# A change to a kernel

A Trainium2 kernel in Tile. Each change is traced through the code before it is run; then its result is given, and at the end why.

## The inputs

From the reference program:

~~~python
D_MODEL = 1024
BATCH = 1
SEQ = 1024
DEPTH = 1
GRID_W = 64
CTX_LEN = 256
N_DIR = 2
DN_HEADS = 4
DN_HEAD_DIM = 128
DN_WIDTH = DN_HEADS * DN_HEAD_DIM
DN_CHUNK = 64
SHORT_CONV = 3
S5_WIDTH = 512
S5_GROUP = 16
S5_GROUPS = S5_WIDTH // S5_GROUP
S5_STATE = 64
D_FF = 2816
FFN_CONV = 3
N_BRANCH = 2
N_MOD = 6
RMS_EPS = 1e-6
L2_EPS = 1e-6
IN_SIZES = (DN_WIDTH, DN_WIDTH, DN_WIDTH, DN_WIDTH, N_DIR * DN_HEADS, N_DIR * DN_HEADS, S5_WIDTH, D_MODEL, D_MODEL)
IN_COLS = 4 * DN_WIDTH + 2 * N_DIR * DN_HEADS + S5_WIDTH + N_BRANCH * D_MODEL
kernel_name = "hybrid_gdn_s5_convffn_block"
~~~

The reference program's inputs, by name, type and shape:

~~~text
x: float32 [1, 1024, 1024]
c: float32 [1, 1024]
ctx: float32 [1, 256, 1024]
c_ctx: float32 [1024]
w_ada: float32 [1, 1024, 6144]
b_ada: float32 [1, 6144]
norm1_w: float32 [1, 1024]
w_in: float32 [1, 1024, 4624]
dn_conv_w: float32 [1, 3, 1536]
dn_a_log: float32 [1, 2, 4]
dn_dt_bias: float32 [1, 2, 4]
dn_norm_w: float32 [1, 128]
w_a_out: float32 [1, 512, 1024]
s5_a_re: float32 [1, 2, 32, 64]
s5_a_im: float32 [1, 2, 32, 64]
s5_log_step: float32 [1, 2, 32]
s5_b_re: float32 [1, 2, 32, 64, 16]
s5_b_im: float32 [1, 2, 32, 64, 16]
s5_c_re: float32 [1, 2, 32, 16, 64]
s5_c_im: float32 [1, 2, 32, 16, 64]
s5_d: float32 [1, 512]
w_glu: float32 [1, 512, 1024]
b_glu: float32 [1, 1024]
w_b_out: float32 [1, 512, 1024]
w_o: float32 [1, 1024, 1024]
norm2_w: float32 [1, 1024]
w_up: float32 [1, 1024, 5632]
ffn_conv_w: float32 [1, 3, 3, 5632]
w_down: float32 [1, 2816, 1024]
norm_f_w: float32 [1024]
~~~

## The kernel

This version passes the check below. Parts that the changes do not touch are left out, as marked.

~~~python
from contextlib import ExitStack, nullcontext
from itertools import chain
import concourse.bass as bass
import concourse.tile as tile
from concourse import mybir
F32 = mybir.dt.float32
F32R = mybir.dt.float32r
F16 = mybir.dt.float16
BF16 = mybir.dt.bfloat16
AF = mybir.ActivationFunctionType
OP = mybir.AluOpType
PSUM = bass.MemoryType.PSUM
DRAM = bass.MemoryType.DRAM
D = 1024
T = 1024
TC = 256
TA = T + TC
KT = D // 128
NH = 4
NCH = TA // 128
NCX = TC // 128
FF = 2816
NFT = 2 * FF // 128
C_Q, C_K, C_V, C_Z, C_BA, C_U, C_G7, C_G8 = 0, 512, 1024, 1536, 2048, 2064, 2576, 3600
EPS = 1e-6
LATE_GATES = 4
TWO_PI_PARTS = (6.28125, 0.0019350051879882812, 3.019916050561733e-07)
def r32(ap):
    return ap.bitcast(F32)
class Banks:
    def __init__(self, pool, bufs):
        self.pool, self.bufs = pool, bufs
    def tile(self, shape, dt, tag, name):
        return self.pool.tile(shape, dt, tag=tag, name=name, bufs=self.bufs[tag])
class Zones:
    def __init__(self, where):
        self.where, self.pools = where, {}
    def tile(self, shape, dt, name, tag=None, bufs=1):
        return self.pools[self.where[tag or name]].tile(shape, dt, tag=tag or name, name=name, bufs=bufs)
DELTA_ZONES = {n: z for z, names in {
# ... lines 41 to 45 left out
class Kernel:
    def __init__(self, tc, ins, out, stack):
        self.tc, self.nc, self.ins, self.out, self.es = tc, tc.nc, ins, out, stack
        self.dbg = {}
        self.flip = 0
    def pool(self, name, bufs=1, **kw):
        return self.es.enter_context(self.tc.tile_pool(name=name, bufs=bufs, **kw))
    def tap(self, name, ap):
        if name in self.dbg:
            self.nc.sync.dma_start(self.dbg[name], ap)
    def copy(self, out, in_):
        self.flip ^= 1
        if self.flip:
            self.nc.scalar.copy(out, in_)
        else:
            self.nc.vector.tensor_copy(out, in_)
    def transpose(self, out, in_):
        k = in_.shape[0]
        self.nc.tensor.transpose(out, in_, self.ident[:k, :k])
    def rsqrt(self, pool, out, in_, mul, add, name):
        n = in_.shape[1]
        t = pool.tile([128, n], F32, name=name)
        self.nc.gpsimd.tensor_scalar(out=t, in0=in_, scalar1=mul, scalar2=add, op0=OP.mult, op1=OP.add)
        self.nc.gpsimd.tensor_tensor(out=out, in0=t, in1=self.mhalf[:, :n], op=OP.pow)
    def consts(self):
        nc = self.nc
        c = self.cpool = self.pool("const")
        cm = c.tile([128, 3, 128], F32, name="cm")
        nc.sync.dma_start(cm, self.ins["consts"][:, 0:3, :])
        self.ident, self.m_le, self.m_ge = (cm[:, i, :] for i in range(3))
        self.mhalf = c.tile([128, 64], F32, name="mhalf")
        nc.gpsimd.memset(self.mhalf, -0.5)
        self.ones = c.tile([128, 128], F32, name="ones")
        nc.vector.memset(self.ones, 1.0)
    def rows_to_cols(self, pool, ps, parts, name):
        nc = self.nc
        n = sum(p.shape[0] for p in parts)
        rows = pool.tile([128, 128], F32, name="rows")
        at = 0
# ... lines 85 to 87 left out
        tp = ps.tile([128, 512], F32, tag="tp", name="rc_ps")
        self.transpose(tp[:, :n], rows[:n, :])
        cols = self.cpool.tile([128, n], F32, name=name)
        nc.vector.tensor_copy(cols, tp[:, :n])
        return cols
    def startup(self, p, s5):
# ... lines 94 to 100 left out
        th = p.tile([128, 16], F32, name="th")
        nc.scalar.activation(th, colA[:, 0:16], AF.Tanh, scale=0.5)
        nc.vector.tensor_scalar(out=th, in0=th, scalar1=0.5, scalar2=0.5, op0=OP.mult, op1=OP.add)
        self.sT = self.cpool.tile([128, KT, 2], F32, name="sT")
        for r in range(2):
            nc.vector.tensor_mul(self.sT[:, :, r], th[:, r * 8:r * 8 + 8], colA[:, r * 8:r * 8 + 8])
        mods = [ps.tile([128, 512], F32, tag=("big" if i < 2 else "dl"), name="mods") for i in range(4)]
        xnT = p.tile([128, KT, TA], F32, name="xnT")
        ss = p.tile([128, NCH], F32, name="ss")
        rs = p.tile([128, NCH], F32, name="rs")
        next(s5)
        with self.tc.tile_pool(name="p0t", bufs=1, reuse_waits="tile") as tmp:
            todo = [(h, k) for h in range(2) for k in range(KT)]
            for i in range(NCH):
                src = ins["x"][0, i * 128:(i + 1) * 128, :] if i < 8 else ins["ctx"][0, (i - 8) * 128:(i - 7) * 128, :]
                xt = tmp.tile([128, D], F32, name="xt", bufs=4)
                nc.sync.dma_start(xt, src)
                sq = tmp.tile([128, D], BF16, name="sq")
# ... lines 119 to 121 left out
                for g in range(2):
                    tp = ps.tile([128, 4, 128], F32, tag="tp", name="xtp")
# ... lines 124 to 128 left out
                for h, k in todo[(8 * i) // 5:(8 * i + 8) // 5]:
                    wa = tmp.tile([128, D], F32, name="wa", bufs=5)
# ... lines 131 to 134 left out
        mcp = ps.tile([128, 16, 2], F32, tag="tp", name="mcp")
        for b in range(4):
            mrow = p.tile([2, 512], F32, name="mrow")
# ... lines 138 to 140 left out
        modc = p.tile([128, 16, 2], F32, name="modc")
        nc.vector.tensor_add(modc, mcp, colA[:, 24:40, None].to_broadcast([128, 16, 2]))
        am = p.tile([128, 8, 2], F32, name="am")
# ... lines 144 to 147 left out
    def modulate(self, p, xnT, am, modc):
        nc = self.nc
        self.hl = [None, None]
        for i in (1, 0):
            hp = self.es_hl[i].enter_context(self.tc.tile_pool(name="hl%d" % i, bufs=1, side="right", reuse_waits="tile"))
            self.hl[i] = [hp.tile([128, KT, 512], F32R, name="hl%d_%s" % (i, e)) for e in ("hi", "lo")]
        self.hc = [self.hcq.tile([128, KT, TC], F32R, tag="hcq", name="hc_" + e, bufs=2) for e in ("hi", "lo")]
# ... lines 155 to 162 left out
    def late_cols(self, p):
        ins = self.ins
        b_ada = ins["b_ada"].rearrange("o (r p) -> (o r) p", p=128)
        self.colB = self.rows_to_cols(p, self.ps, [
            ins["dn_conv_w"].rearrange("o t (r p) -> (o t r) p", p=128),
            ins["dn_norm_w"],
            ins["norm2_w"].rearrange("o (r p) -> (o r) p", p=128),
            b_ada[16:40, :],
            ins["b_glu"].rearrange("o (r p) -> (o r) p", p=128)], "colB")
        self.dnw = self.colB[:, 36:37]
    def w_tile(self, src, kt, eng=None, own=None):
        nc = self.nc
        m = src.shape[1]
        raw = self.wp.tile([128, KT, 128], F32, name="w_raw", bufs=2)
        nc.sync.dma_start(raw[:, :kt, :m], src.rearrange("(k p) m -> p k m", p=128))
        p, tag, bufs = own or (self.wp, "w", 2)
        hi = p.tile([128, KT, 128], F32R, tag=tag + "_hi", name="w_hi", bufs=bufs)
        lo = p.tile([128, KT, 128], F32R, tag=tag + "_lo", name="w_lo", bufs=bufs)
        self.rounded = nc.scalar.copy(hi[:, :kt, :m], raw[:, :kt, :m]).ins
        self.lowered = (eng or nc.gpsimd).tensor_sub(lo[:, :kt, :m], raw[:, :kt, :m], r32(hi[:, :kt, :m])).ins
        return hi, lo
    def gemm3(self, out, w, h, kt, m=128, sl=slice(None)):
        nc = self.nc
        n = 0
        for k in range(kt):
            for a, b in ((0, 0), (0, 1), (1, 0)):
                nc.tensor.matmul(out, lhsT=w[a][:, k, :m], rhs=h[b][k][:, sl] if isinstance(h[b], list) else h[b][:, k, sl], start=(n == 0), stop=(n == 3 * kt - 1))
                n += 1
    def proj(self, col, m=128, ctx=True, parts=3):
        w = self.w_tile(self.ins["w_in"][0, :, col:col + m], KT)
        units = [(self.hl[0], 512), (self.hl[1], 512)]
        if ctx:
            units.append((self.hc, 256))
        for i, (h, n) in enumerate(units[:parts]):
            ps = self.ps.tile([128, 512], F32, tag="big", name="pj")
            self.gemm3(ps[:m, :n], w, h, KT, m)
            yield i, ps[:m, :n]
    def cmul(self, e, outr, outi, ar, ai, br, bi, t):
        e1, e2 = e
        e1.tensor_mul(t[0], ar, br)
        e2.tensor_mul(t[1], ai, bi)
        e1.tensor_mul(t[2], ar, bi)
        e2.tensor_mul(t[3], ai, br)
        e1.tensor_sub(outr, t[0], t[1])
        e2.tensor_add(outi, t[2], t[3])
    def s5_setup(self, sp, tmp):
        nc, ins, ps = self.nc, self.ins, self.ps
        v = nc.vector
        G = 32
        car = tmp.tile([32, 2, 2, 64], F32, name="car")
        nc.sync.dma_start(car[:, 0], ins["s5_a_re"].rearrange("o r g n -> g (o r) n"))
        nc.sync.dma_start(car[:, 1], ins["s5_a_im"].rearrange("o r g n -> g (o r) n"))
        st = tmp.tile([128, G], F32, name="st")
        for r in range(2):
            nc.sync.dma_start(st[r * 64:(r + 1) * 64, :], ins["s5_log_step"][0, r:r + 1, :].to_broadcast([64, G]))
        ap = ps.tile([128, 512], F32, tag="dl", name="a_ps")
        for i in range(2):
            self.transpose(ap[:, i * G:(i + 1) * G], car[:, i].rearrange("g r n -> g (r n)"))
        a = tmp.tile([128, 2, G], F32, name="a")
        v.tensor_copy(a, ap[:, :2 * G].rearrange("p (i g) -> p i g", g=G))
        def t(name, *shape):
            return tmp.tile([128] + list(shape or (G,)), F32, name="s5" + name)
        def exp(x):
            k, r, q = t("ek"), t("er"), t("eq")
            b = tmp.tile([128, G], mybir.dt.int32, name="s5eb")
            v.tensor_scalar(out=x, in0=x, scalar1=-88.0, scalar2=88.0, op0=OP.max, op1=OP.min)
            v.tensor_scalar(out=k, in0=x, scalar1=1.4426950408889634, scalar2=12582912.0, op0=OP.mult, op1=OP.add)
            v.tensor_scalar_add(k, k, -12582912.0)
            v.scalar_tensor_tensor(out=r, in0=k, scalar=-0.693359375, in1=x, op0=OP.mult, op1=OP.add)
            v.scalar_tensor_tensor(out=r, in0=k, scalar=2.12194440e-4, in1=r, op0=OP.mult, op1=OP.add)
            horner(q, r, [1 / 40320.0, 1 / 5040.0, 1 / 720.0, 1 / 120.0, 1 / 24.0, 1 / 6.0, 0.5, 1.0])
            v.tensor_scalar(out=b, in0=k, scalar1=8388608.0, scalar2=1065353216.0, op0=OP.mult, op1=OP.add)
            v.scalar_tensor_tensor(out=x, in0=q, scalar=1.0, in1=b.bitcast(F32), op0=OP.add, op1=OP.mult)
        def horner(out, x, coef):
            v.tensor_scalar_mul(out, x, coef[0])
            for k in coef[1:]:
                v.scalar_tensor_tensor(out=out, in0=out, scalar=k, in1=x, op0=OP.add, op1=OP.mult)
# ... lines 240 to 244 left out
        def reduce(x):
            k = t("red")
            v.tensor_scalar(out=k, in0=x, scalar1=0.15915494309189535, scalar2=12582912.0, op0=OP.mult, op1=OP.add)
            v.tensor_scalar_add(k, k, -12582912.0)
            for c in TWO_PI_PARTS:
                v.scalar_tensor_tensor(out=x, in0=k, scalar=-c, in1=x, op0=OP.mult, op1=OP.add)
# ... lines 251 to 298 left out
        self.s5_rho = sp.tile([128, G], F32, name="s5_rho")
# ... lines 300 to 303 left out
        def ts(*shape):
            n = 1
            for d in shape:
                n *= d
            names = "abc"[:len(shape)]
            pat = "p (" + " ".join(names) + ") -> p " + " ".join(names)
            return [x[:, :n].rearrange(pat, **dict(zip(names, shape))) for x in scr]
        vv = (v, v)
        def bc(x, n):
            return x[:, :, None].to_broadcast([128, G, n])
# ... lines 314 to 318 left out
        cld = tmp.tile([128, 2, 4, 2, 64], F32, name="cld")
        bld = tmp.tile([32, 2, 2, 1024], F32, name="bld")
# ... lines 321 to 325 left out
        self.s5_d = sp.tile([16, G], F32, name="s5_d")
        nc.sync.dma_start(self.s5_d, ins["s5_d"].rearrange("o (g q) -> q (o g)", q=16))
        self.s5_msk = sp.tile([128, 192], F32, name="s5_msk")
        nc.sync.dma_start(self.s5_msk, ins["s5_reset"])
        bb = tmp.tile([128, 2, G, 16], F32, name="bb")
        for i in range(2):
            bp = ps.tile([128, 16, G], F32, tag="dl", name="b_ps")
# ... lines 333 to 335 left out
        self.s5_c = sp.tile([128, 2, G, 16], F32, name="s5_c")
        for i in range(2):
            cp = ps.tile([128, 4, 128], F32, tag="dl", name="c_ps")
# ... lines 339 to 343 left out
        self.s5_bb = sp.tile([128, 2, G, 16], F32, name="s5_bb")
# ... lines 345 to 358 left out
        self.s5_w = sp.tile([128, 2, G, 28], F32, name="s5_w")
# ... lines 360 to 364 left out
        self.s5_ph = sp.tile([128, 2, G, 8], F32, name="s5_ph")
        pg = tmp.tile([128, 2, G, 8], F32, name="pg")
# ... lines 367 to 371 left out
        self.s5_pg = sp.tile([128, 2, G, 8], F32, name="s5_pg")
        self.cmul(vv, self.s5_pg[:, 0], self.s5_pg[:, 1], pg[:, 0], pg[:, 1], bc(wr[:, 0], 8), bc(wi[:, 0], 8), ts(G, 8))
    def s5_half(self, p, hb, uc, ux, ysb):
# ... lines 375 to 378 left out
        t4 = [p.tile([128, 768], F32, name="s5t%d" % i) for i in range(4)]
        def outer(outr, outi, xr, xi, yr, yi, n, m, eng):
            t = [x[:, :4 * n * m].rearrange("p (g i q) -> p g i q", g=4, i=n) for x in t4]
            a, b = [x[:, :, :, None].to_broadcast([128, 4, n, m]) for x in (xr, xi)]
            c, d = [x[:, :, None, :].to_broadcast([128, 4, n, m]) for x in (yr, yi)]
            self.cmul(eng, outr, outi, a, b, c, d, t)
        vg = (v, g_)
        ph, pg, cc, bb, w = self.s5_ph, self.s5_pg, self.s5_c, self.s5_bb, self.s5_w
        hh = p.tile([128, 2, 4, 8, 16], F32, name="s5h")
        gg = p.tile([128, 2, 4, 8, 16], F32, tag="s5r", name="s5g", bufs=2)
        for out, x, y, first, second in ((hh, ph, cc, v.tensor_add, v.tensor_sub),
                                         (gg, pg, bb, v.tensor_sub, v.tensor_add)):
            t = [p.tile([128, 4, 8, 16], F32, name="s5o%d" % i) for i in range(2)]
# ... lines 392 to 399 left out
        tt = p.tile([128, 2, 768], F32, name="s5tt")
# ... lines 401 to 403 left out
        rho = p.tile([128, 4, 192], F32, name="s5rho")
        g_.tensor_tensor(rho, self.s5_msk[:, None, :].to_broadcast([128, 4, 192]),
                         self.s5_rho[:, gs, None].to_broadcast([128, 4, 192]), op=OP.mult)
        gt = p.tile([128, 2, 4, 128], F32, name="s5gt")
        for i in range(2):
            tp = ps.tile([128, 4, 128], F32, tag="tp", name="g_ps")
# ... lines 410 to 412 left out
        u = p.tile([128, 4, 192], F32, name="s5u")
        for k in range(2):
            tp = ps.tile([128, 512], F32, tag="tp", name="u_ps")
# ... lines 416 to 422 left out
        e_sb = p.tile([16, 4, 240], F32, tag="s5r", name="s5e", bufs=2)
        dd = p.tile([16, 4, 16], F32, name="s5dd")
        g_.tensor_tensor(dd, self.s5_d[:, gs, None].to_broadcast([16, 4, 16]),
                         self.ident[0:16, None, 0:16].to_broadcast([16, 4, 16]), op=OP.mult)
        ef = ps.tile([128, 512], F32, tag="dl", name="ef_ps")
        eb = ps.tile([128, 512], F32, tag="dl", name="eb_ps")
        for k in range(4):
            g = g0 + k
            for i in range(2):
                for rows, out, lo in ((slice(0, 64), ef, 0), (slice(64, 128), eb, 1)):
                    nc.tensor.matmul(out[0:16, k * 112:(k + 1) * 112], lhsT=bb[rows, i, g, :],
                                     rhs=hh[rows, i, k, lo:lo + 7, :].rearrange("p i q -> p (i q)"),
# ... lines 435 to 443 left out
        tm = p.tile([128, 4, 128], F32, name="s5tm")
# ... lines 445 to 448 left out
        for k in range(2):
            ks = slice(2 * k, 2 * k + 2)
            sp_ = []
            for i in range(2):
                s = ps.tile([128, 512], F32, tag="dl", name="s_ps")
# ... lines 454 to 464 left out
        zo = p.tile([128, 2, 770], F32, name="s5zo")
# ... lines 466 to 473 left out
        x = p.tile([128, 2, 4, 128], F32, tag="s5r", name="s5x", bufs=2)
# ... lines 475 to 483 left out
        yp = ps.tile([128, 4, 128], F32, tag="dl", name="y_ps")
# ... lines 485 to 492 left out
    def u_proj(self, p, u_d):
        for ct in range(4):
            for i, pj in self.proj(C_U + ct * 128):
                n = pj.shape[1]
                t = p.tile([128, 512], F32, tag="gth", name="ust", bufs=2)
                self.copy(t[:, :n], pj)
                self.nc.sync.dma_start(u_d[ct][:, i * 512:i * 512 + n], t[:, :n])
            yield
    def s5(self, p, u_d, y_d, up):
        nc, ps = self.nc, self.ps
        for ct in range(4):
            ut = p.tile([128, TA], F32, name="s5ut")
            nc.sync.dma_start(ut, u_d[ct])
            uc = p.tile([128, 8, 8, 16], F32, name="s5uc")
            ux = p.tile([32, 8, 8, 16], F32, name="s5ux")
            for k in range(2):
                for src, dst, n in ((ut[:, 0:T], uc, 128), (ut[:, T:TA], ux, 32)):
                    tp = ps.tile([128, 4, 128], F32, tag="tp", name="u1_ps")
# ... lines 511 to 514 left out
            ysb = p.tile([128, 8, 8, 16], F32, name="s5y")
            for h in range(2):
                self.s5_half(p, 2 * ct + h, uc, ux, ysb)
            yt = p.tile([128, 128, 8], F32, name="s5yt")
            for k in range(2):
                tp = ps.tile([128, 4, 128], F32, tag="tp", name="y1_ps")
# ... lines 521 to 526 left out
    def gates(self, p, g7_d, g8_d):
        nc = self.nc
        for col, dst in ((C_G8, g8_d), (C_G7, g7_d)):
            for ct in range(8):
                late = col == C_G7 and ct >= 8 - LATE_GATES
                for i, pj in self.proj(col + ct * 128, ctx=False, parts=1 if late else 2):
                    th = p.tile([128, 512], F32, tag="gth", name="gth", bufs=2)
                    nc.scalar.activation(th, pj, AF.Tanh, scale=0.5)
                    nc.sync.dma_start(dst[ct][:, i * 512:(i + 1) * 512], th)
    def late_gates(self, d, g7_d, banks, tags):
        nc = self.nc
        for ct in range(8 - LATE_GATES, 8):
            c0 = C_G7 + ct * 128
            w = self.w_tile(self.ins["w_in"][0, :, c0:c0 + 128], KT, nc.vector)
            pg = self.ps.tile([128, 512], F32, tag=banks[ct % 2], name="pg")
            self.gemm3(pg, w, self.hl[1], KT)
            th = d.tile([128, 512], F32, tag=tags[ct % 2], name="gth")
            nc.scalar.activation(th, pg, AF.Tanh, scale=0.5)
            nc.sync.dma_start(g7_d[ct][:, 512:], th)
    def z_proj(self, d, z_d, i, banks, tags):
        nc = self.nc
        for ct in range(4):
            c0 = C_Z + ct * 128
            w = self.w_tile(self.ins["w_in"][0, :, c0:c0 + 128], KT, (None, nc.vector)[i])
            pz = self.ps.tile([128, 512], F32, tag=banks[ct % 2], name="pz")
            self.gemm3(pz, w, self.hl[i], KT)
            th = d.tile([128, 512], F32, tag=tags[ct % len(tags)], name="zth")
            nc.scalar.activation(th, pz, AF.Tanh, scale=0.5)
            nc.vector.scalar_tensor_tensor(out=th, in0=th, scalar=1.0, in1=pz, op0=OP.add, op1=OP.mult)
            nc.sync.dma_start(z_d[ct][:, i * 512:(i + 1) * 512], th)
            yield
    def decay_setup(self, tmp):
# ... lines 559 to 561 left out
        bat = tmp.tile([16, TA], F32, name="bat")
        for i, pj in self.proj(C_BA, 16):
            self.copy(bat[:, i * 512:i * 512 + pj.shape[1]], pj)
        bp = ps.tile([128, NCH, 16], F32, tag="tp", name="ba_ps")
# ... lines 566 to 568 left out
        self.beta = p.tile([128, NCH, 8], F32, name="beta")
# ... lines 570 to 573 left out
        prm = tmp.tile([128, 2, 8], F32, name="dprm")
# ... lines 575 to 577 left out
        x = tmp.tile([128, NCH, 8], F32, name="dx")
        v.tensor_add(x, bp[:, :, 8:16], prm[:, 1, None, :].to_broadcast([128, NCH, 8]))
        e, s, y = (tmp.tile([128, NCH, 8], F32, name="d" + n) for n in "esy")
# ... lines 581 to 591 left out
        g = tmp.tile([128, NCH, 8], F32, name="dg")
        v.scalar_tensor_tensor(out=g, in0=x, scalar=-1.0, in1=prm[:, 0, None, :].to_broadcast([128, NCH, 8]),
                               op0=OP.mult, op1=OP.mult)
        self.g_hl = [p.tile([128, NCH, 8], F32R, name="dg_hi"), p.tile([128, NCH, 8], F32R, name="dg_lo")]
        v.tensor_copy(self.g_hl[0], g)
        v.tensor_sub(self.g_hl[1], g, r32(self.g_hl[0]))
        self.mr = [p.tile([128, 128], F32R, name="mgt_r"), p.tile([128, 128], F32R, name="mlt_r")]
        ms = tmp.tile([128, 2, 128], F32, name="dmask")
# ... lines 600 to 602 left out
        dp = ps.tile([128, 3, NCH, 8], F32, tag="tp", name="dec_ps")
        for r in range(2):
            hs = slice(4 * r, 4 * r + 4)
            for k, m in enumerate(((self.m_le, ms[:, 0], self.ones), (self.m_ge, ms[:, 1], self.ones))[r]):
                nc.tensor.matmul(dp[:, k, :, hs], lhsT=m, rhs=g[:, :, hs], start=True, stop=True)
        self.dec = p.tile([128, 3, NCH, 8], F32, name="dec")
        nc.scalar.activation(self.dec, dp, AF.Exp)
        self.egn = p.tile([128, NCH, 8], F32, name="egn")
        v.tensor_scalar_mul(self.egn, self.dec[:, 0], -1.0)
    def qkv(self, cv, side, z, early):
# ... lines 613 to 616 left out
        for c in (5, 6, 4, 7, 0, 1, 3, 8, 2, 9):
            for d, n in ((self.kT, "kT"), (self.ktok, "ktok"), (self.vtok, "vtok")):
                d[c] = self.kv.tile([128, NH, 128], F32, name="%s%d" % (n, c))
        self.qT = [None, None]
        W = TA + 4
        raws = [cv.tile([128, W], F32, name="cvraw%d" % i) for i in range(2)]
# ... lines 623 to 626 left out
        def segs(what):
            return ((0, TC), (TC + 2, W - 2))[what == "q":]
        def project(n, what, h):
# ... lines 630 to 632 left out
            for i, pj in self.proj(col, ctx=what != "q"):
                at = TC + 3 + i * 512 if i < 2 else 1
                nc.scalar.copy(raw[:, at:at + pj.shape[1]], pj)
            c = cv.tile([128, W - 2], F32, name="cvc", bufs=2)
            o0 = segs(what)[0][0]
# ... lines 638 to 648 left out
        def groups(what):
            return ((0, 2), (2, 6), (6, 10))[what == "q":]
        def tokens(what, h, c):
            out = []
            for c0, c1 in groups(what):
                m = c1 - c0
                tp = ps.tile([128, 4, 128], F32, tag="tp", name="kq_ps")
# ... lines 656 to 662 left out
                ss = cv.tile([128, 4], F32, name="kss", bufs=2)
                sq = cv.tile([128, 128], F32, name="ksq")
                for k in range(m):
                    nc.scalar.activation(sq, tp[:, k, :], AF.Square, accum_out=ss[:, k:k + 1])
                rs = cv.tile([128, 4], F32, name="krs", bufs=2)
# ... lines 668 to 677 left out
        def back(what, h, dsts):
            if what == "q" and h % 2 == 0:
                self.qT[h // 2] = self.hcq.tile([128, 2, NCH - NCX, 128], F32, tag="hcq", name="qT%d" % (h // 2), bufs=2)
            for (c0, c1), dst in zip(groups(what), dsts):
                tq = ps.tile([128, 4, 128], F32, tag="tp", name="kqT_ps")
                for k in range(c1 - c0):
                    self.transpose(tq[:, k, :], dst[k])
                if what == "q":
                    self.copy(self.qT[h // 2][:, h % 2, c0 - NCX:c1 - NCX, :], tq[:, :c1 - c0])
                    continue
                for k in range(c1 - c0):
                    self.copy(self.kT[c0 + k][:, h, :], tq[:, k])
# ... lines 690 to 706 left out
    def delta_setup(self, p):
        nc, ins = self.nc, self.ins
        lv = p.tile([128, 2, 5, 128], F16, name="lvl")
        nc.sync.dma_start(lv[:, 0], ins["lvl_f"][:, 0:5, :])
        nc.sync.dma_start(lv[:, 1], ins["lvl_b"][:, 0:5, :])
        self.lvl = lv
        self.blocks = {}
        self.ident16 = p.tile([128, 128], F16, name="ident16")
        nc.vector.tensor_copy(self.ident16, self.ident)
        self.nident16 = p.tile([128, 128], F16, name="nident16")
        nc.vector.tensor_scalar_mul(self.nident16, self.ident, -1.0)
    def block(self, p, name):
        if name not in self.blocks:
            self.blocks[name] = p.tile([128, 2 * NH, 128], F16, name=name)
            self.nc.vector.memset(self.blocks[name], 0.0)
        return self.blocks[name]
    def turn(self, p, n, shape, dt, name, own, spare):
        if n < own + 2:
            k = n % own
        else:
            k = (own, *range((own + 2) % own, own), *range((own + 2) % own))[(n - own - 2) % (own + 1)]
        if k < own:
            return p.tile(shape, dt, name="%s_%d" % (name, k), tag="%s_%d" % (name, k))
        return self.kv.tile(shape, dt, name="%s_%d" % (name, k), tag=spare)
    def delta_u(self, n, cs, tile, tag):
        nc, ps = self.nc, self.ps
        v, g_ = nc.vector, nc.gpsimd
        def b3(x):
            return x[:, :, None].to_broadcast([128, NH, 128])
        def bank():
            return ps.tile([128, NH, 128], F32, tag=tag, name="dps")
        u = tile([128, 2 * NH, 128], F32, "u32", n)
        ats = []
        for r in range(2):
            c = cs[r]
            hs = slice(4 * r, 4 * r + 4)
            sp = bank()
            for i in range(2):
                gm = tile([128, NH, 128], F32R, "gm%d" % i, n)
# ... lines 746 to 753 left out
            for out, cmp in ((es, OP.is_gt), (ei, OP.is_ge)):
                if cmp == OP.is_gt or c >= NCX:
                    g_.affine_select(out=out, in_=ei, pattern=[[0, NH], [sg, 128]], base=0, channel_multiplier=-sg,
                                     compare_op=cmp, fill=0.0)
            kp = bank()
            for h in range(NH):
                nc.tensor.matmul(kp[:, h, :], lhsT=self.kT[c][:, h, :], rhs=self.kT[c][:, h, :], start=True, stop=True)
# ... lines 761 to 766 left out
    def delta_pre(self, p, n, cs, given=None):
        nc, ps = self.nc, self.ps
        v, g_ = nc.vector, nc.gpsimd
        X = 2 * NH
        f3 = "p h i -> p (h i)"
        def m3(x, k=NH):
            return x[:, None, :].to_broadcast([128, k, 128])
        par = "ab"[n % 2]
        def bank(tag="pt"):
            return ps.tile([128, 512], F32, tag=tag, name="dps")
        lvb = bank("l" + par).rearrange("p (j x i) -> p j x i", j=2, x=X)
        def grp(t):
            return t.rearrange("p (h i) -> p h i", h=NH)
        def own(shape, dt, name, n):
            if name[:2] == "ei":
                return self.turn(p, n, shape, dt, name, 3, ("ktok1", "vtok1")[int(name[2])])
            return p.tile(shape, dt, name=name, bufs=2 if name == "es" else 1)
# ... lines 784 to 788 left out
        G = [slice(32 * g, 32 * g + 32) for g in range(4)]
        Rf, Qf = self.block(p, "Rf%d" % (n % 2)), self.block(p, "Qf%d" % (n % 2))
        def masked(l):
            us = p.tile([128, X, 128], F16, name="us" + par)
            for r in range(2):
                v.tensor_mul(us[:, 4 * r:4 * r + 4], uh[:, 4 * r:4 * r + 4], m3(self.lvl[:, r, l, :]))
            return us
        def cm(name):
            return p.tile([128, X, 32], F16, name=name + par, bufs=2)
        R, Q = cm("Rc"), cm("Qc")
# ... lines 799 to 802 left out
        for l in range(1, 5):
            us = masked(l)
            pp = lvb[:, 0]
            for x in range(X):
                nc.tensor.matmul(pp[:, x, :], lhsT=us[:, x, :], rhs=Q[:, x, :], start=True, stop=True)
            pe = self.block(p, "Pe%d" % (2 * (n % 2) + l % 2))
            for g in G:
                nc.scalar.copy(pe[g, :, g], pp[g])
            rp = lvb[:, 1]
            for x in range(X):
                nc.tensor.matmul(rp[:, x, :], lhsT=pe[:, x, :], rhs=R[:, x, :], start=True, stop=True)
            Rn, Q = cm("Rc"), cm("Qc")
            v.tensor_add(Rn, rp, R)
            R = Rn
# ... lines 817 to 821 left out
        def pairs(r):
            return ((0, 1), (2, 3)) if r == 0 else ((1, 0), (3, 2))
        p5 = bank()[:, :128].rearrange("p (h i) -> p h i", h=NH)
        for h in range(NH):
            for r in range(2):
                for a, b in pairs(r):
                    nc.tensor.matmul(p5[G[b], h, :], lhsT=uh[G[a], 4 * r + h, G[b]], rhs=Q[G[a], 4 * r + h, :],
                                     start=True, stop=True)
        P5 = p.tile([128, NH, 32], F16, name="P5" + par)
        nc.scalar.mul(P5, p5, -1.0)
        r5 = bank()[:, :128].rearrange("p (h i) -> p h i", h=NH)
        q5 = bank()[:, :128].rearrange("p (h i) -> p h i", h=NH)
        for h in range(NH):
            for r in range(2):
                for a, b in pairs(r):
                    nc.tensor.matmul(q5[G[b], h, :], lhsT=R[G[b], 4 * r + h, :], rhs=P5[G[b], h, :], start=True, stop=True)
        for h in range(NH):
            for r in range(2):
                for a, b in pairs(r):
                    nc.tensor.matmul(r5[G[a], h, :], lhsT=P5[G[b], h, :], rhs=R[G[b], 4 * r + h, :], start=True, stop=True)
        for r in range(2):
            hs = slice(4 * r, 4 * r + 4)
            for a, b in pairs(r):
                nc.scalar.copy(Qf[G[b], hs, G[a]], q5[G[b]])
                v.tensor_copy(Rf[G[a], hs, G[b]], r5[G[a]])
        H = (slice(0, 64), slice(64, 128))
        p6 = bank()[:, :256].rearrange("p (h i) -> p h i", h=NH)
        for h in range(NH):
            for r in range(2):
                A, B = H[r], H[1 - r]
                nc.tensor.matmul(p6[B, h, :], lhsT=uh[A, 4 * r + h, B], rhs=Qf[A, 4 * r + h, A], start=True, stop=True)
        P6 = p.tile([128, NH, 64], F16, name="P6" + par)
        nc.scalar.mul(P6, p6, -1.0)
        r6 = bank()[:, :256].rearrange("p (h i) -> p h i", h=NH)
        q6 = bank()[:, :256].rearrange("p (h i) -> p h i", h=NH)
        for h in range(NH):
            for r in range(2):
                A, B = H[r], H[1 - r]
                nc.tensor.matmul(q6[B, h, :], lhsT=Rf[B, 4 * r + h, B], rhs=P6[B, h, :], start=True, stop=True)
        for h in range(NH):
            for r in range(2):
                A, B = H[r], H[1 - r]
                nc.tensor.matmul(r6[A, h, :], lhsT=P6[B, h, :], rhs=Rf[B, 4 * r + h, B], start=True, stop=True)
        for r in range(2):
            A, B = H[r], H[1 - r]
            hs = slice(4 * r, 4 * r + 4)
            nc.scalar.copy(Qf[B, hs, A], q6[B])
            v.tensor_copy(Rf[A, hs, B], r6[A])
        yield
        out = []
        eh = p.tile([128, X, 128], F16, name="eh")
        el = p.tile([128, X, 128], F16, name="el")
        dl = p.tile([128, X, 128], F16, name="dl")
        for r in range(2):
            hs = slice(4 * r, 4 * r + 4)
            f1 = grp(bank())
            f1f = f1.rearrange(f3)
            def mm(o, l, x, start=False, stop=False):
                nc.tensor.matmul(o, lhsT=l, rhs=x, start=start, stop=stop, skip_group_check=True)
# ... lines 881 to 887 left out
            v.scalar_tensor_tensor(out=el[:, hs], in0=f1, scalar=-1.0, in1=eh[:, hs], op0=OP.mult, op1=OP.subtract)
            d = grp(bank())
            for h in range(NH):
                x = 4 * r + h
# ... lines 892 to 898 left out
            R2 = p.tile([128, NH, 128], F32, name="R2_%d" % r, bufs=2)
# ... lines 900 to 902 left out
    def delta_step(self, p, c, r, R2, last):
        nc, ps = self.nc, self.ps
        v = nc.vector
        hs = slice(4 * r, 4 * r + 4)
        kd = p.tile([128, NH, 128], F32, name="kd%d" % r)
        nc.gpsimd.tensor_tensor(kd, self.ktok[c], self.dec[:, 1, c, hs, None].to_broadcast([128, NH, 128]), op=OP.mult)
        S = self.S[r]
        y = p.tile([128, NH, 128], F32, name="y%d" % r, bufs=2)
        if S is not None and not last:
            Sd = p.tile([128, NH, 128], F32, name="Sd%d" % r)
# ... lines 913 to 915 left out
        else:
            kp = ps.tile([128, NH, 128], F32, tag="s%d" % r, name="ks_ps")
# ... lines 918 to 923 left out
        tp = ps.tile([128, NH, 128], F32, tag="s%d" % r, name="ty_ps")
# ... lines 925 to 928 left out
        if not last:
            dp = ps.tile([128, NH, 128], F32, tag="s%d" % r, name="ds_ps")
            for h in range(NH):
                nc.tensor.matmul(dp[:, h, :], lhsT=kd[:, h, :], rhs=vn[:, h, :], start=True, stop=True)
            Sn = p.tile([128, NH, 128], F32, name="S%d" % r, bufs=2)
# ... lines 934 to 939 left out
    def delta_out(self, p, c, r, at, S, vn, first, tag):
# ... lines 941 to 943 left out
        def bank():
            return ps.tile([128, NH, 128], F32, tag=tag, name="o_ps")
        oq = bank()
        for h in range(NH):
            nc.tensor.matmul(oq[:, h, :], lhsT=self.qT[h // 2][:, h % 2, c - NCX, :], rhs=S[:, h, :], start=True, stop=True)
        if tag == "so" and r == 0:
            ob = p.tile([128, NH, 128], F32, name="ob")
        else:
            ob = self.kv.tile([128, NH, 128], F32, name="ob", tag={"p1": "kT1", "la": "ktok0", "so": "kT0"}[tag])
        for h in range(NH):
            nc.scalar.mul(ob[:, h], oq[:, h], self.dec[:, 0, c, 4 * r + h:4 * r + h + 1])
        qp = bank()
        for h in range(NH):
            nc.tensor.matmul(qp[:, h, :], lhsT=self.kT[c][:, h, :], rhs=self.qT[h // 2][:, h % 2, c - NCX, :],
                             start=True, stop=True)
        v.tensor_mul(at, qp, at)
        op = bank()
        for h in range(NH):
            nc.tensor.matmul(op[:, h, :], lhsT=at[:, h, :], rhs=vn[:, h, :], start=True, stop=True)
        if first:
            v.tensor_add(o, op, ob)
# ... lines 965 to 967 left out
    def delta_post(self, p, c, z_d, sz, bank):
        nc, ps = self.nc, self.ps
        o = self.o[:, c]
        ss = p.tile([128, NH], F32, name="oss")
        sq = p.tile([128, 128], F32, name="osq")
        for h in range(NH):
            nc.scalar.activation(sq, o[:, h], AF.Square, accum_out=ss[:, h:h + 1])
        rs = p.tile([128, NH], F32, name="ors")
        self.rsqrt(p, rs, ss, 4.0 / 128, 4.0 * EPS, "ort")
        nc.gpsimd.tensor_tensor(o, o, rs[:, :, None].to_broadcast([128, NH, 128]), op=OP.mult)
        tp = bank("on_ps")
        for h in range(NH):
            self.transpose(tp[:, h, :], o[:, h, :])
# ... lines 981 to 984 left out
    def delta_order(self):
        return list(range(NCH)), list(range(NCX))[::-1] + list(range(NCX, NCH))[::-1]
    def delta(self, p, z_d, begun):
# ... lines 988 to 991 left out
        for n in range(NCH):
# ... lines 993 to 1002 left out
            for c in posts if n < NCH - 2 else ():
                def bank(name):
                    return self.ps.tile([128, NH, 128], F32, tag="so", name=name)
                sz = p.tile([128, NH, 128], F32, name="sz")
                self.delta_post(p, c, z_d, sz, bank)
            if n < NCH - 2:
                posts = []
            seen.update(cs)
        return posts
    def ada_late(self, p, dst):
        nc, ps, ins = self.nc, self.ps, self.ins
        self.modc = dst.tile([128, 24], F32, name="modc")
        self.mod5 = dst.tile([128, D], F32, name="mod5")
        for m in range(4):
            for i in range(2):
                sl = slice(i * 512, (i + 1) * 512)
                acc = p.tile([128, 512], F32, name="ada_acc")
                for k in range(KT):
                    wa = p.tile([128, 512], F32, name="ada_w", bufs=3)
# ... lines 1022 to 1031 left out
                mp = ps.tile([128, 512], F32, tag="dl", name="ada_ps")
# ... lines 1033 to 1038 left out
                else:
                    br = p.tile([1, 512], F32, tag="ada_b", name="ada_b")
# ... lines 1041 to 1045 left out
        self.mod2h = dst.tile([128, 8], F32, name="mod2h")
        nc.vector.tensor_scalar_mul(self.mod2h, self.modc[:, 0:8], 0.5)
        self.a2 = dst.tile([128, 8], F32, name="a2")
        nc.vector.scalar_tensor_tensor(out=self.a2, in0=self.modc[:, 16:24], scalar=1.0, in1=self.colB[:, 37:45],
                                       op0=OP.add, op1=OP.mult)
        self.bglu = dst.tile([128, 8], F32, name="bglu")
        nc.vector.tensor_scalar_mul(self.bglu, self.colB[:, 69:77], 0.5)
    def split(self, pair, sl, x, eng=None):
        self.nc.scalar.copy(pair[0][sl], x)
        (eng or self.nc.gpsimd).tensor_sub(pair[1][sl], x, r32(pair[0][sl]))
    def late_posts(self, p, z_d, cs):
        def bank(name):
            return self.ps.tile([128, NH, 128], F32, tag="dn", name=name, bufs=2)
        sz = [p.tile([128, NH, 128], F32, name="sz%d" % c) for c in cs]
        for t, c in zip(sz, cs):
            self.delta_post(p, c, z_d, t, bank)
            self.ya_split(c)
            yield
    def glu(self, gp, tmp, y_d, side, done):
        nc, ps, ins = self.nc, self.ps, self.ins
        y = [[tmp.tile([128, T], F32R, name="y%d_%s" % (ct, e)) for ct in range(4)] for e in ("hi", "lo")]
# ... lines 1067 to 1071 left out
        self.gl = [gp.tile([128, 4, T], F32R, name="gl_hi"), gp.tile([128, 4, T], F32R, name="gl_lo")]
        for ct in range(4):
# ... lines 1074 to 1082 left out
            for w in (w1, w2):
                pp.append(ps.tile([128, T], F32, tag="up", name="gl12", bufs=3))
# ... lines 1085 to 1087 left out
            for i in range(2):
                sl = slice(i * 512, (i + 1) * 512)
                z1 = tmp.tile([128, 512], F32, name="z1")
                t2 = tmp.tile([128, 512], F32, name="t2")
# ... lines 1092 to 1095 left out
    def ya_tiles(self, p):
        self.ya = [[p.tile([128, NH, 512], F32R, tag="ya%d%s" % (i, e), name="ya%d_%s" % (i, e)) for e in ("hi", "lo")]
                   for i in range(2)]
    def ya_split(self, c):
        at = c % 4 * 128
        self.split(self.ya[c // 4], (slice(None), slice(None), slice(at, at + 128)), self.o[:, c], self.nc.vector)
    def merge(self, mp, tmp, g7_d, g8_d):
        nc, ps, ins = self.nc, self.ps, self.ins
        self.mix = [[mp[i].tile([128, KT, 512], F32R, name="mix%d_%s" % (i, e)) for e in ("hi", "lo")] for i in range(2)]
        for ct in range(KT):
# ... lines 1106 to 1109 left out
            for d in (g7_d, g8_d):
                ts.append([tmp.tile([128, 512], F32, tag="t%d" % len(ts), name="t78", bufs=2) for i in range(2)])
                for i in range(2):
                    nc.sync.dma_start(ts[-1][i], d[ct][:, i * 512:(i + 1) * 512])
            for w, h in ((wa, None), (wb, self.gl)):
                pp.append(ps.tile([128, T], F32, tag="up", name="pab", bufs=3))
# ... lines 1116 to 1127 left out
    def out_proj(self, tmp, i, side):
        nc, ps, ins = self.nc, self.ps, self.ins
        def add(ct, ot):
            tp = ps.tile([128, 4, 128], F32, tag="dn", name="ot_ps", bufs=2)
            for j in range(4):
                self.transpose(tp[:, j, :], ot[:, j * 128:(j + 1) * 128])
            x2 = self.x2[:, 4 * i:4 * i + 4, ct * 128:(ct + 1) * 128]
            nc.vector.tensor_add(x2, tp, x2)
        for ct in range(KT):
# ... lines 1137 to 1140 left out
            pw = ps.tile([128, 512], F32, tag="up", name="pw", bufs=3)
            self.gemm3(pw, w, self.mix[i], KT)
            ot = tmp.tile([128, 512], F32, tag="t0", name="ot", bufs=2)
# ... lines 1144 to 1148 left out
    def norm2(self, hp, tmp, g):
        nc, ps = self.nc, self.ps
        h2 = [hp.tile([128, KT, 512], F32R, name="h2%d_%s" % (g, e)) for e in ("hi", "lo")]
        self.h2.append(h2)
        xs = []
        for i in range(4):
            x2 = self.x2[:, 4 * g + i]
            ss = tmp.tile([128, 1], F32, name="n2ss", bufs=2)
            if i % 2 == 0:
                pair = tmp.tile([128, 2, D], F32, tag="ya%d%s" % (i // 2, "hi"), name="xn")
            xn = pair[:, i % 2]
            nc.scalar.activation(xn, x2, AF.Square, accum_out=ss)
            rs = tmp.tile([128, 1], F32, name="n2rs", bufs=2)
# ... lines 1162 to 1165 left out
        for k in range(KT):
            tp = ps.tile([128, 512], F32, tag="dn", name="xn_ps", bufs=2)
            for i in range(4):
                self.transpose(tp[:, i * 128:(i + 1) * 128], xs[i][:, k * 128:(k + 1) * 128])
            h = tmp.tile([128, 512], F32, tag="ya%dlo" % (k % 2), name="h2f")
# ... lines 1171 to 1174 left out
    def up_weights(self, ct, own=None):
        return self.w_tile(self.ins["w_up"][0, :, ct * 128:(ct + 1) * 128], KT, own=own)
    def up_start(self, w):
        u = self.ps.tile([128, T], F32, tag="up", name="up_ps", bufs=3)
        self.gemm3(u[:, 0:512], w, self.h2[0], KT)
        return u
    def ffn(self, fp, begun):
# ... lines 1182 to 1184 left out
        GD = 2
# ... lines 1186 to 1189 left out
        def conv(ct, halves=1):
# ... lines 1191 to 1196 left out
            acc = fp.tile([128, T], F32, tag="cacc", name="cacc", bufs=3)
# ... lines 1198 to 1216 left out
        def products(out, group, i, h, first, last):
            n, e = 0, 3 * len(group) - 1
            for g, w in group:
                for a, b in ((0, 0), (0, 1), (1, 0)):
                    nc.tensor.matmul(out, lhsT=g[a][:, i * 128:(i + 1) * 128], rhs=w[b][:, h * 512:(h + 1) * 512],
                                     start=(first and n == 0), stop=(last and n == e))
                    n += 1
        def down(group):
            for i in range(8):
                for h in range(2):
                    dn = ps.tile([128, 512], F32, tag="dn", name="dn_ps", bufs=2)
                    products(dn, group, i, h, True, True)
                    x2 = self.x2[:, i, h * 512:(h + 1) * 512]
                    v.tensor_add(x2, dn, x2)
        def down_last(old, new, is_):
            banks = []
            for i in is_:
                if i % 4 < 3:
                    u = ps.tile([128, T], F32, tag="up", name="dn2_ps", bufs=3)
                    banks.append([u[:, 0:512], u[:, 512:1024]])
                else:
                    banks.append([ps.tile([128, 512], F32, tag="dn", name="dn_ps", bufs=2) for _ in range(2)])
# ... lines 1239 to 1247 left out
        def down_weights(j):
            with self.tc.issue_after(self.lowered):
                raw = fp.tile([128, D], F32, tag="wd_raw", name="wd_raw", bufs=2)
                nc.sync.dma_start(raw, ins["w_down"][0, j * 128:(j + 1) * 128, :])
                nc.gpsimd.tensor_mul(raw, raw, self.mod5)
                wd = [fp.tile([128, D], F32R, tag="wd_hi", name="wd_hi", bufs=3),
                  fp.tile([128, D], F32R, tag="wd_lo", name="wd_lo", bufs=3)]
                self.split(wd, slice(None), raw)
            return wd
        gs, wds = [], []
        for j in range(nj):
# ... lines 1259 to 1263 left out
            if end:
                wds.append(down_weights(j))
                self.nf, self.sq = [fp.tile([128, D], F32, tag="wd_raw", name=n, bufs=2) for n in ("nf", "fsq")]
                nc.sync.dma_start(self.nf, ins["norm_f_w"][None, :].to_broadcast([128, D]))
            gp = [fp.tile([128, T], F32R, name="g_hi", bufs=3), fp.tile([128, T], F32R, name="g_lo", bufs=3)]
# ... lines 1269 to 1278 left out
    def final(self, tmp, i):
        nc = self.nc
        x2 = self.x2[:, i]
        y = tmp.tile([128, D], F32, tag="cacc", name="fy", bufs=3)
        ss = tmp.tile([128, 1], F32, name="fss", bufs=2)
        nc.scalar.activation(self.sq, x2, AF.Square, accum_out=ss)
        rs = tmp.tile([128, 1], F32, name="frs", bufs=2)
        self.rsqrt(tmp, rs, ss, 1.0 / D, EPS, "frt")
        nc.vector.scalar_tensor_tensor(out=y, in0=x2, scalar=rs, in1=self.nf, op0=OP.mult, op1=OP.mult)
        nc.sync.dma_start(self.out[0, i * 128:(i + 1) * 128, :], y)
    def ffn_cols(self, tmp, dst):
# ... lines 1290 to 1292 left out
        self.colC = dst.tile([128, n], F32, name="colC")
        for a in range(0, n, 128):
            m = min(128, n - a)
            rt = tmp.tile([128, 128], F32, tag="ada_b", name="crow")
            nc.sync.dma_start(rt[:m], rows[a:a + m, :])
            tp = ps.tile([128, 512], F32, tag="tp", name="crow_ps")
# ... lines 1299 to 1301 left out
    def run(self):
        tc = self.tc
        def P(**kw):
            return tc.tile_pool(bufs=1, reuse_waits="tile", **kw)
        self.consts()
        dp = self.pool("scratch", space=DRAM)
        y_d = dp.tile([4, 128, T], F32, name="y_d")
        z_d = dp.tile([4, 128, T], F32, name="z_d")
        u_d = dp.tile([4, 128, TA], F32, name="u_d")
        g7_d = dp.tile([8, 128, T], F32, name="g7_d")
        g8_d = dp.tile([8, 128, T], F32, name="g8_d")
        rs = self.es.enter_context(ExitStack())
        self.hcq = rs.enter_context(P(name="hcq", side="right"))
        with ExitStack() as p1:
# ... lines 1316 to 1340 left out
            with P(name="cv") as cv:
                with P(name="ada") as tmp:
                    side = chain(self.ada_late(tmp, late), self.ffn_cols(tmp, late))
                    def early(shape, dt, name, n):
                        if name == "u32":
                            return cv.tile(shape, dt, name=name, tag="cvraw%d" % n)
                        return tmp.tile(shape, dt, name=name, tag="ada_w", bufs=3)
# ... lines 1348 to 1369 left out
        self.o = op.tile([128, NCH - NCX, NH, 128], F32, name="o")
# ... lines 1371 to 1376 left out
        with ExitStack() as m1, ExitStack() as m0:
# ... lines 1378 to 1388 left out
            self.x2 = xp.tile([128, 8, D], F32, name="x2")
# ... lines 1390 to 1422 left out
_INS = ["x", "c", "ctx", "c_ctx", "w_ada", "b_ada", "norm1_w", "w_in", "dn_conv_w", "dn_a_log", "dn_dt_bias",
# ... lines 1424 to 1426 left out
def build(tc, ins, out):
    with ExitStack() as es:
        Kernel(tc, ins, out, es).run()
def kernel(**inputs):
# ... lines 1431 to 1437 left out
    for n, a in given.items():
        arrays["in_" + n] = a
        ins[n] = nc.dram_tensor("in_" + n, a.shape, mybir.dt.from_np(a.dtype), kind="ExternalInput").ap()
    out = nc.dram_tensor("out_0", (1, T, D), F32, kind="ExternalOutput").ap()
# ... lines 1442 to 1446 left out
~~~

## The check

Each version is built for the chip and then run in the instruction-level simulator with its race detector on. The run must end, and the outputs must be finite and agree with the reference within bounds. A version can fail by a data race, a semaphore race, a deadlock, NaN or inf, wrong values, a read of memory that it has not written, or a refusal by the build. The simulator fills memory that was never written with NaN and refuses most reads of bytes that still belong to an earlier tile. Tile gives a tile its slot at its first write; tiles of one tag take their slots in the order in which the code first writes them, while other ready work may be reordered; a deadlock over slots is found when the kernel is built.

## Change 1, to the kernel above

~~~diff
--- before.py
+++ after.py
@@ -539,7 +539,8 @@
             c0 = C_G7 + ct * 128
             w = self.w_tile(self.ins["w_in"][0, :, c0:c0 + 128], KT, nc.vector)
             pg = self.ps.tile([128, 512], F32, tag=banks[ct % 2], name="pg")
-            self.gemm3(pg, w, self.hl[1], KT)
+            for sl in (slice(0, 256), slice(256, 512)):
+                self.gemm3(pg[:, sl], w, self.hl[1], KT, sl=sl)
             th = d.tile([128, 512], F32, tag=tags[ct % 2], name="gth")
             nc.scalar.activation(th, pg, AF.Tanh, scale=0.5)
             nc.sync.dma_start(g7_d[ct][:, 512:], th)
@@ -549,7 +550,8 @@
             c0 = C_Z + ct * 128
             w = self.w_tile(self.ins["w_in"][0, :, c0:c0 + 128], KT, (None, nc.vector)[i])
             pz = self.ps.tile([128, 512], F32, tag=banks[ct % 2], name="pz")
-            self.gemm3(pz, w, self.hl[i], KT)
+            for sl in (slice(0, 256), slice(256, 512)) if i else (slice(None),):
+                self.gemm3(pz[:, sl], w, self.hl[i], KT, sl=sl)
             th = d.tile([128, 512], F32, tag=tags[ct % len(tags)], name="zth")
             nc.scalar.activation(th, pz, AF.Tanh, scale=0.5)
             nc.vector.scalar_tensor_tensor(out=th, in0=th, scalar=1.0, in1=pz, op0=OP.add, op1=OP.mult)
@@ -774,7 +776,10 @@
         par = "ab"[n % 2]
         def bank(tag="pt"):
             return ps.tile([128, 512], F32, tag=tag, name="dps")
-        lvb = bank("l" + par).rearrange("p (j x i) -> p j x i", j=2, x=X)
+        lb = bank("l" + par)
+        lvb = lb.rearrange("p (j x i) -> p j x i", j=2, x=X)
+        def part(at, n):
+            return lb[:, at:at + n * NH].rearrange("p (h i) -> p h i", h=NH)
         def grp(t):
             return t.rearrange("p (h i) -> p h i", h=NH)
         def own(shape, dt, name, n):
@@ -821,7 +826,7 @@
         yield
         def pairs(r):
             return ((0, 1), (2, 3)) if r == 0 else ((1, 0), (3, 2))
-        p5 = bank()[:, :128].rearrange("p (h i) -> p h i", h=NH)
+        p5 = part(0, 32)
         for h in range(NH):
             for r in range(2):
                 for a, b in pairs(r):
@@ -830,7 +835,7 @@
         P5 = p.tile([128, NH, 32], F16, name="P5" + par)
         nc.scalar.mul(P5, p5, -1.0)
         r5 = bank()[:, :128].rearrange("p (h i) -> p h i", h=NH)
-        q5 = bank()[:, :128].rearrange("p (h i) -> p h i", h=NH)
+        q5 = part(256, 32)
         for h in range(NH):
             for r in range(2):
                 for a, b in pairs(r):
@@ -845,7 +850,7 @@
                 nc.scalar.copy(Qf[G[b], hs, G[a]], q5[G[b]])
                 v.tensor_copy(Rf[G[a], hs, G[b]], r5[G[a]])
         H = (slice(0, 64), slice(64, 128))
-        p6 = bank()[:, :256].rearrange("p (h i) -> p h i", h=NH)
+        p6 = part(0, 64)
         for h in range(NH):
             for r in range(2):
                 A, B = H[r], H[1 - r]
@@ -853,7 +858,7 @@
         P6 = p.tile([128, NH, 64], F16, name="P6" + par)
         nc.scalar.mul(P6, p6, -1.0)
         r6 = bank()[:, :256].rearrange("p (h i) -> p h i", h=NH)
-        q6 = bank()[:, :256].rearrange("p (h i) -> p h i", h=NH)
+        q6 = part(0, 64)
         for h in range(NH):
             for r in range(2):
                 A, B = H[r], H[1 - r]
~~~

### Trace

1. The hunks, in order.
- `late_gates`: one `gemm3` into `pg` [128,512] becomes two, into columns 0:256 and 256:512 of the same bank, with `sl` cutting `self.hl[1]`.
- `z_proj`: the same split of `pz` for `i` = 1; for `i` = 0 one call with `slice(None)`.
- `delta_pre`: the tile of tag "la"/"lb" gets the name `lb`; `part(at, n)` views columns `at:at+4n` as [128,4,n].
- `p5` moves from a "pt" bank to `lb` columns 0:128.
- `q5` moves to `lb` columns 256:384; `r5` stays on "pt".
- `p6` moves to `lb` columns 0:256.
- `q6` moves to `lb` columns 0:256; `r6` stays on "pt".

2. Shapes in the split `gemm3`. `self.hl[i]` is a list of two tiles [128,8,512]. `h[b]` is a tile, so `rhs=h[b][:, k, sl]` is [128,256], `lhsT=w[a][:, k, :128]`, and the output is [128,256] F32 in PSUM. The conditional expression in `z_proj` gives a tuple of two slices or `(slice(None),)`, and `pz[:, slice(None)]` is the whole tile.

3. Does the second group's `start` damage the first half? Each call sets `n = 0`, runs 3·8 = 24 matmuls, with `start=(n == 0)` and `stop=(n == 23)`. Matmuls 0 to 23 build columns 0:256. Matmul 24 carries `start`. The Trainium skill, "PSUM — Partial Sum Buffer", states that such a matmul clears the written-bits of the whole bank on the quadrants it writes but leaves the data, and that matmuls start and complete in program order. The first group is finished by then and nothing accumulates into 0:256 later. Matmuls 25 to 47 add into 256:512, where matmul 24 set the bits. `nc.scalar.activation(th, pg, AF.Tanh, scale=0.5)` reads all 512 columns, all written, and Tile orders it after both groups. In `z_proj` the `scalar_tensor_tensor` reads `pz` after `th`, as before. Values per column are unchanged.

4. Layout of `lb`. 512 columns as (j=2, x=8, i=32): `pp = lvb[:, 0]` is columns 0:256, `rp = lvb[:, 1]` is 256:512. `part(0,32)` is 0:128, `part(256,32)` is 256:384, `part(0,64)` is 0:256; all lie inside the bank. The parameter `n` of `part` is local and leaves the step number `n` alone.

5. Are `pp` and `rp` dead when `p5` and `q5` overwrite them? At l = 4, `nc.scalar.copy(pe[g, :, g], pp[g])` reads 0:256 and `v.tensor_add(Rn, rp, R)` reads 256:512. Lines 817 to 821 are left out. All traced accesses to `lb` in the loop come before `p5` in code order, and Tile tracks write-after-read on the tile, so the `p5` matmuls follow those reads.

6. `p5`. For r = 0 the pairs (a,b) are (0,1), (2,3); for r = 1, (1,0), (3,2). Outputs land on `G[b]` = quadrants 1, 3, 0, 2, from row tiles 0, 2, 1, 3. For h = 0..3 each quadrant gets columns 32h:32h+32, so all of [128, 0:128] is written before `nc.scalar.mul(P5, p5, -1.0)`. Every matmul has `start=True, stop=True`, so stale bits from the level loop do not matter. Each quadrant is written by one row tile only, so no two row tiles meet in one bank and quadrant within `p5`.

7. Do different row tiles now meet in one quadrant of `lb` across groups? The Trainium skill, "PSUM — Partial Sum Buffer", warns that two TensorE writes from different row tiles of one tiling mode into one bank and quadrant collide, and queue order alone does not separate them. Each boundary between two groups of one tiling mode whose row tiles differ on one quadrant of `lb` needs a real dependency or an explicit drain.
- Last `rp` write to first `p5` write: `p5` reads `Q[G[a]]`, the `Q` made by `cm("Qc")` after the `rp` matmuls of l = 4; its writer is left out. Columns 0:128 overlap `pp`, so `p5` follows the `pe` copies, and `v.tensor_add(Rn, rp, R)` reads the bank on VectorE after the `rp` matmuls and before `p5`. Tile serialises same-bank accesses of two engines within one tensor, so `p5` follows that add, which follows the completed `rp` writes.
- `p5` to `q5`: `q5[G[b]]` comes from row tile b, while `p5[G[b]]` came from row tile a. But `rhs=P5[G[b], h, :]`, and `P5` is written by one ScalarE instruction that reads all of `p5`. Every `q5` matmul is behind the completion of all 16 `p5` matmuls.
- Within `q5`: quadrant b is written from row tile b only.

8. `q5` to `p6`. `nc.scalar.copy(Qf[G[b], hs, G[a]], q5[G[b]])` runs four times, one per quadrant, each reading all four h. The first `p6` matmul (h = 0, r = 0) writes partitions 64:128, columns 0:64, and reads `Qf[0:64, 0, 0:64]`. That operand depends only on the copy from quadrant 1. Could the write to quadrants 2 and 3 meet the ScalarE reads of `q5[G[3]]` and `q5[G[2]]` at columns 256:384 of the same bank? The address ranges are disjoint, so a data edge does not order them. Both are views of the one tile `lb`, and Tile's bank tracking orders any two engines on one bank of a tensor, so the TensorE write waits for those ScalarE reads. Those reads follow the `q5` writes of their quadrants, which also separates the row tiles. The overlap with `p5` columns 0:128 is a write after the read by the `P5` multiply, long complete.

9. `p6` to `q6` on the same columns. `p6[B, h, :]` covers partitions 64:128 (r = 0) and 0:64 (r = 1), columns 64h:64h+64, in total [128, 0:256]. `nc.scalar.mul(P6, p6, -1.0)` reads it whole into SBUF. The `q6` matmuls take `rhs=P6[B, h, :]`, so they overwrite `p6` only after that read. No later line reads `p6`: `r6` uses `lhsT=P6[B, h, :]`. `q6[B]` is fully written with `start=True` before `nc.scalar.copy(Qf[B, hs, A], q6[B])`. `v.tensor_copy(Rf[A, hs, B], r6[A])` reads the separate "pt" bank, so ScalarE and VectorE stay on different banks; the same holds for `r5`.

10. Slots. The `lb` tile of step n is now held until the `q6` copies instead of the end of the level loop. The next tile of that tag belongs to step n+2. Could step n+2 need the slot while step n cannot finish? Step n's work up to `q6` needs "pt" slots for `r5` and `r6`, each released after its VectorE copies. A cycle would need a "pt" tile of a later step, first written before `r5`/`r6` of step n, to depend on `lb` of step n+2. "pt" tiles in `delta_pre` of step n+2 come after its level loop. The interleaving in `delta` and the `bufs` of the tags are left out. The printed lines show two parity tags, so at most steps n and n+1 hold level banks together, and "pt" demand falls from six tiles to two in this stretch. No space is added.

11. Weighing. No fault follows from the printed lines. The split accumulations are sequential, every `lb` matmul starts its own group, and each overwrite is behind the read it could damage. The riskiest new access is the `p6` write into `lb` beside the ScalarE reads of `q5`, closed by `lb = bank("l" + par)` making both views of one tile under Tile's bank ordering; `q6` over `p6` is closed by `rhs=P6[B, h, :]`. The remaining possibilities are a reported bank conflict, then a slot deadlock from the longer life of `lb`. The version should pass.

Verdict before the run: it passes the check (chance of passing: 82 in 100).

### Result

The version passed the check.

## Why change 1 passed

A near version failed with a data race:

~~~text
PsumBankConflict: PSUM bank conflict (core 0): PE WRITE(dps_5840) and the earlier PE WRITE(dps_5840) both use PSUM bank 0, partitions 0-31, and nothing orders them: the earlier instruction is PE instruction #3302 and engine PE is only synchronized with PE instructions through #3269. PSUM collision: two Tensor Engine matmuls from different row tiles (stationary operands at SBUF partitions 0 and 32, tiling mode 32x32) write the same PSUM bank quadrant (partitions 0-31 and 0-31) without ordering. The PE array runs different row tiles of one tiling mode concurrently; on trn2 this is NRT error 1004 (PSUM_COLLISION) at 4 or more fp32 columns per matmul and silently wrong sums at 1-2 columns.
[cut]
~~~

From that version to this one:

~~~diff
--- before.py
+++ after.py
@@ -540,5 +540,6 @@
             w = self.w_tile(self.ins["w_in"][0, :, c0:c0 + 128], KT, nc.vector)
             pg = self.ps.tile([128, 512], F32, tag=banks[ct % 2], name="pg")
-            self.gemm3(pg, w, self.hl[1], KT)
+            for sl in (slice(0, 256), slice(256, 512)):
+                self.gemm3(pg[:, sl], w, self.hl[1], KT, sl=sl)
             th = d.tile([128, 512], F32, tag=tags[ct % 2], name="gth")
             nc.scalar.activation(th, pg, AF.Tanh, scale=0.5)
@@ -550,5 +551,6 @@
             w = self.w_tile(self.ins["w_in"][0, :, c0:c0 + 128], KT, (None, nc.vector)[i])
             pz = self.ps.tile([128, 512], F32, tag=banks[ct % 2], name="pz")
-            self.gemm3(pz, w, self.hl[i], KT)
+            for sl in (slice(0, 256), slice(256, 512)) if i else (slice(None),):
+                self.gemm3(pz[:, sl], w, self.hl[i], KT, sl=sl)
             th = d.tile([128, 512], F32, tag=tags[ct % len(tags)], name="zth")
             nc.scalar.activation(th, pz, AF.Tanh, scale=0.5)
@@ -833,5 +835,5 @@
         P5 = p.tile([128, NH, 32], F16, name="P5" + par)
         nc.scalar.mul(P5, p5, -1.0)
-        r5 = part(128, 32)
+        r5 = bank()[:, :128].rearrange("p (h i) -> p h i", h=NH)
         q5 = part(256, 32)
         for h in range(NH):
@@ -856,5 +858,5 @@
         P6 = p.tile([128, NH, 64], F16, name="P6" + par)
         nc.scalar.mul(P6, p6, -1.0)
-        r6 = part(256, 64)
+        r6 = bank()[:, :256].rearrange("p (h i) -> p h i", h=NH)
         q6 = part(0, 64)
         for h in range(NH):
~~~

The exposed place is the pair of back-to-back matmul loops for `q5` and `r5`. The message states the rule, and the Trainium skill, "PSUM — Partial Sum Buffer", agrees: matmuls from different row tiles of one tiling mode must not write one bank and quadrant unordered.

`q5[G[b], h, :]` takes `lhsT=R[G[b], 4 * r + h, :]`, so quadrant b is written from row tile b. `r5[G[a], h, :]` takes `lhsT=P5[G[b], h, :]`, so quadrant a is written from row tile b. Both loops need only `P5` and `R`; no data edge links them.

The near version had `r5 = part(128, 32)` beside `q5 = part(256, 32)` in one tile `lb`. Pair (1,0) writes `q5` partitions 0-31 from SBUF partition 0; pair (0,1) writes `r5` partitions 0-31 from SBUF partition 32. That matches the message: partitions 0 and 32, mode 32x32, both `dps_5840`. Instruction #3302, the earlier of the two, is likely one of these `q5` writes.

`r5 = bank()[:, :128]` keeps them apart: `r5` is its own "pt" tile, live beside `lb`, hence another bank, and each of its quadrants has one row tile. `r6 = bank()[:, :256]` does the same: `q6[B]` comes from rows B, `r6[A]` from rows B, so sharing `lb`, as the near version did, would likely collide too (the printed message does not show it). In `lb`, the `q5`, `p6` and `q6` writes each sit behind ScalarE reads of the group before; `p5` follows the level loop, where the last printed read is VectorE's `v.tensor_add(Rn, rp, R)` and some lines are left out. The chip was not run.

The trace in hindsight. The forecast was right. Steps 7 to 9 decided it, applying the row-tile rule to `p5`, `q5`, `p6` and `q6` inside `lb`. The tightest place was missed: step 9 credited the "pt" banks of `r5` and `r6` only with separating ScalarE from VectorE, not the `q5` and `r5` matmuls, and step 11 ranked another access riskiest. One sentence of step 10 does not hold in general: "The next tile of that tag belongs to step n+2" overlooks `delta_out`, whose `bank()` allocates with `tag=tag` and whose dict has the key "la", so an `o_ps` tile can be the next one in that slot. Steps 5 and 7 rested on left-out lines: the writer of `Q` is not printed. Step 10's "at most steps n and n+1" rested on unseen `bufs` and `delta`. The pass settles the slot deadlock doubt at the build, and the bank conflict doubt for the simulator only.

To carry over. When PSUM outputs of sub-128-row matmuls are packed into one tile, list for each quadrant which SBUF row tile writes it, and check that two groups of one tiling mode with different row tiles on one quadrant have a real dependency or an explicit drain between them, or separate tiles.
